# A change to a kernel

A Trainium2 kernel in raw Bass. Each change is traced through the code before it is run; then its result is given, and at the end why.

## The inputs

From the reference program:

~~~python
D_MODEL = 1024
BATCH = 1
SEQ = 512
DEPTH = 1
N_MIXERS = 2
HEAD_DIM = 64
MIX_WIDTH = 3 * D_MODEL // 4
MEM_WIDTH = D_MODEL - MIX_WIDTH
MEM_HEADS = 4
MEM_HEAD_DIM = MEM_WIDTH // MEM_HEADS
MEM_TOKENS = 256
RWKV_HEADS = MIX_WIDTH // HEAD_DIM
DECAY_LORA = 64
ICLR_LORA = 64
GATE_LORA = 128
RWKV_COLS = 3 * MIX_WIDTH + DECAY_LORA + ICLR_LORA + GATE_LORA
RWKV_IN = RWKV_COLS + MEM_WIDTH
DIFF_HEADS = MIX_WIDTH // (2 * HEAD_DIM)
DIFF_IN = 3 * MIX_WIDTH + MEM_WIDTH
D_FF = 4 * D_MODEL
N_RWKV_LAYERS = (DEPTH + N_MIXERS - 1) // N_MIXERS
N_DIFF_LAYERS = DEPTH // N_MIXERS
Q_BLOCK = 128
RMS_EPS = 1e-6
GN_EPS = 64e-5
GRID_W = 64
NA_HEADS = 8
NA_KH_MAX = 8
NA_KW = 16
NA_QCB = NA_KW
NA_SPAN = 2 * NA_KW
SW_HEADS = 8
SW_KV_HEADS = 2
SW_WINDOW = 128
SW_BLOCK = 128
T5_BUCKETS = 32
T5_MAX_DIST = 128
FFN_HIDDEN = -(-8 * D_MODEL // (3 * 256)) * 256
A_W = NA_HEADS * HEAD_DIM
B_QW = SW_HEADS * HEAD_DIM
B_KVW = SW_KV_HEADS * HEAD_DIM
IN_WIDTH = sum(IN_WIDTHS)
def setup_inputs(seed=0):
    out = dict(first_inputs(seed))
    for name, value in second_inputs(seed + 1).items():
        if name != "x":
            out[name + "_2"] = value
    return out
def setup_inputs(seed=0):
    import zlib
    import numpy as np
    out = dict(_drawn_inputs(seed))
    spreads = {}
    factors = {'mem_norm_g': 8.0,
     'mem_q_norm_g': 8.0,
     'mem_k_norm_g': 8.0,
     'rw_w2': 5.353,
     'rw_a0': 3.283,
     'rw_k_k': 2.709,
     'rw_lnx_b': 8.0,
     'norm_mix_2': 5.753,
     'q_norm_a_2': 8.0,
     'k_norm_a_2': 8.0,
     'rpb_a_2': 8.0,
     'q_norm_b_2': 8.0,
     'k_norm_b_2': 8.0,
     'sink_b_2': 8.0,
     't5_table_2': 8.0,
     'norm_ffn_2': 8.0}
    for name, (base, spread) in spreads.items():
        noise = np.random.default_rng([zlib.crc32(name.encode()), seed]).standard_normal(out[name].shape)
        drawn = base * np.exp(spread * noise) if base else spread * noise
        out[name] = jnp.asarray(drawn.astype(out[name].dtype))
    for name, factor in factors.items():
        out[name] = (out[name] * factor).astype(out[name].dtype)
    return out
~~~

## The kernel

This version passes the check below. Parts that the changes do not touch are left out, as marked.

~~~python
import itertools
import numpy as np
import concourse.bass as bass
from concourse import mybir
F = mybir.dt.float32
R = mybir.dt.float32r
ALU = mybir.AluOpType
ACT = mybir.ActivationFunctionType
AXX = mybir.AxisListType.X
T = 512
# ... lines 11 to 17 stand in the diff
DECAY = 0.6065306597126334
RMS_EPS = 1e-6
GN_EPS = 64e-5
NW = 3
SINGLE = {3: 3, 29: 4}
QUERIES = ("qm", "qa", "qb")
CONSTS = [("bd64", 128), ("mean", 128), ("ident", 128), ("cent", 128),
          ("mneg", 64), ("mpos", 64), ("inclneg", 64), ("inclpos", 64),
          ("level", 64 * 5), ("first", 64), ("firstt", 64), ("same", 64), ("scan", 512), ("rmseps", 1), ("gneps", 1)]
VECS = [("gmem", 8), ("gmix", 8), ("gffn", 8), ("mu", 20), ("w0", 6), ("a0", 6), ("kk", 6),
        ("ka", 6), ("rk", 6), ("lng", 6), ("lnb", 6), ("gmix2", 8), ("gffn2", 8), ("mq", 1),
        ("mk", 1), ("qa", 1), ("ka2", 1), ("qb", 1), ("kb", 1), ("sink", 8)]
def offsets(table):
    at, out = 0, {}
    for name, n in table:
        out[name] = (at, n)
        at += n
    return out, at
C_AT, NCST = offsets(CONSTS)
V_AT, NVEC = offsets(VECS)
NDER = 20 + 6 + 3 + 12 + 8 + 80
A_SPAN, A_KIND = (0, 64, 192, 256), (0, 1, 1, 2)
def b_span(n):
    return max(0, n - 1), min(4, n + 2)
class Plan:
    def __init__(self):
        self.steps, self.totals, self.numbers = [], {}, {}
    def count(self, kind, *key):
        self.totals[kind] = self.totals.get(kind, 0) + 1
        self.numbers[(kind, *key)] = self.totals[kind]
    def step(self, kind, *key):
        self.steps.append((kind, *key))
        self.count(kind, *key)
class Slots:
    def __init__(self, n):
        self.held, self.last, self.i = [False] * n, [None] * n, 0
        self.at, self.before = {}, {}
    def take(self, user):
        k = self.i
        while self.held[k]:
            k = (k + 1) % len(self.held)
            assert k != self.i
        self.i = (k + 1) % len(self.held)
        self.held[k] = True
        self.at[user], self.before[user] = k, self.last[k]
        self.last[k] = user
    def give(self, user):
        self.held[self.at[user]] = False
    def keep(self, k, user):
        assert not self.held[k]
        self.held[k] = True
        self.at[user], self.before[user] = k, self.last[k]
class Tile:
    def __init__(self, kind, key, unit, ver, ks, n, j0, js):
        self.kind, self.key, self.unit, self.ver, self.ks, self.n = kind, key, unit, ver, list(ks), n
        self.cols = [(j0 + (i if js is None else js[i])) * 128 for i in range(len(self.ks))]
class Sets:
    def __init__(self, n, single):
        self.at, self.before, self.nth = [], [], []
        last, uses, turn = {}, {}, 0
        for u in range(n):
            if u in single:
                k = single[u]
            else:
                k, turn = turn % NW, turn + 1
            uses[k] = uses.get(k, 0) + 1
            self.at.append(k)
            self.before.append(last.get(k))
            self.nth.append(uses[k])
            last[k] = u
def run(gen):
    for _ in gen:
        pass
def turns(*gens):
    gens = list(gens)
    while gens:
        for g in list(gens):
            try:
                yield next(g)
            except StopIteration:
                gens.remove(g)
# ... lines 99 to 114 left out
def weave(main, filler, per):
    due = 0.0
    for weight in main:
        due += per * (weight or 1)
        while due >= 1:
            due -= 1
            next(filler, None)
def blend(main, filler, per):
    due = 0.0
    for room in main:
        due += per * room
        while due > 0:
            took = next(filler, None)
            if took is None:
                break
            due -= took
# ... lines 131 to 134 left out
def spaced(gen, took):
    for _ in gen:
        yield took
def make_plan(units):
    plan = Plan()
    step, count = plan.step, plan.count
# ... lines 141 to 147 left out
    state = {"loads": 0, "splits": 0, "units": 0, "lo": "wlo", "ahead": 1, "held": None}
# ... lines 149 to 153 left out
    def loads(n):
        while state["loads"] < n:
            step("load", state["loads"])
            state["loads"] += 1
    def splits(n, more=True):
        while state["splits"] < min(n, len(units)):
            u = state["splits"]
            if more:
                loads(min(u + NW, len(units)))
            plan.numbers[("lo", u)] = state["lo"]
            step("split", u)
            count(state["lo"], u)
            state["splits"] += 1
    def unit(name):
        u = state["units"]
        assert units[u][0] == name, (units[u][0], name)
        state["units"] += 1
        splits(u + state["ahead"])
# ... lines 172 to 182 left out
    def tile(kind, key, name, ver, ks, n=T, j0=0, keep=None, hold=None, js=None, last=True,
             own=False):
# ... lines 185 to 188 left out
        plan.tiles.append(Tile(kind, key, u, ver, ks, n, j0, js))
# ... lines 190 to 192 left out
        if own:
            M.take(("own", t))
# ... lines 195 to 215 left out
        elif kind == "res" and key[0] is not None:
# ... lines 217 to 222 left out
        if own:
            M.give(("own", t))
        if kind in ("wa", "gd", "slab"):
            if state["held"] is None:
                shift(t)
            else:
                state["held"].append(t)
# ... lines 230 to 261 left out
        if kind == "res" and key[0] is not None:
# ... lines 263 to 273 left out
    def around(g1, g2, mid):
# ... lines 275 to 279 left out
        run(mid)
        run(g1)
        run(g2)
# ... lines 283 to 285 left out
    firsts = [tile(kind, key, ("rw", m), "x", range(8), own=kind == "slab")
# ... lines 287 to 320 left out
    run(first_norm)
    state["held"] = held = []
    for n, g in enumerate(firsts):
        run(g)
# ... lines 325 to 328 left out
    state["held"] = None
    state["ahead"] = NW
    def mem_projections():
        for i in range(2):
            k = tile("km", (i,), ("memk", i), "mem", range(8), n=256)
            yield from itertools.islice(k, 5)
            run(mem_rows)
            yield from k
# ... lines 337 to 350 left out
    def mem_attention():
        def item(n):
# ... lines 353 to 360 left out
            yield from rounds(SOFT_ROUNDS)
# ... lines 362 to 371 left out
        yield from pipeline([item(n) for n in range(8)])
    def projection(p, i):
        state["held"] = held = []
        yield from couples(tile("slab", (p, i), ("rw", 6 * i + p), "x", range(8)))
        state["held"] = None
# ... lines 377 to 389 left out
    def bonus(p):
        step("bo", p)
        ftmp.give(("sq", p))
        yield 1.0
    def ahead(p):
# ... lines 395 to 397 left out
        yield from rates(p)
        yield from k
# ... lines 400 to 408 left out
        yield from r
# ... lines 410 to 416 left out
        yield from v
    def inverse(p):
        two("xm", p)
        yield 1.4
        two("sb", p)
        yield 0.9
        two("na", p)
        yield 0.7
        for kind in ("nb", "vn", "kn"):
            bank(kind, p)
            yield 0.7
        two("sk", p)
        step("ai", p)
        yield 1.0
        for l in range(1, len(LEVELS)):
            if l == 3:
                two("gv", p)
                yield 0.7
            two("t1", p, l)
            if l > 1:
                two("xt", p, l - 1)
            yield 1.6
            if l < len(LEVELS) - 1:
                two("xu", p, l)
                yield 1.4
        bank("yu", p)
        yield 1.2
    def states(p, room=0.2):
        two("uw", p)
        yield 1.0
        two("pd", p)
        yield 0.5
        two("phi", p)
        yield 0.6
        two("yo1", p)
        yield 0.6
        for ch in range(1, NC - 1):
            step("st", p, ch)
            yield room
        bank("yo2", p)
        yield 0.9
    def tail(p):
        step("gsq", p)
        yield 0
        bank("root", "t", p)
        yield 0.9
        yield 0
        bank("tn", p)
        yield 0.5
        yield 0
        bank("tg", p)
        yield 1.0
        step("tlo", p)
        count("Ulo", "mix", p)
        yield 0
    def values_and_queries():
        yield from projection(0, 2)
        for i in range(2):
            yield from couples(tile("qm", (i,), ("rw", 20 + i), "x", range(8)))
    mem_rows = norm(("m",))
    def between():
        square(0)
        yield
        yield
        run(rates(0))
        yield
        yield
        decays(0)
        yield
        for j in range(2):
            step("row", "m", j)
        yield
        step("exps", 0)
        step("kf", 0)
        yield
        yield
        bank("root", "f", 0)
        yield
        next(mem_rows)
        yield
        yield
        bank("kk", 0)
        yield
    filler = between()
    weave(spaced(values_and_queries(), 1), filler, 1)
    run(filler)
    run(mem_projections())
    flush()
    flush()
    state["ahead"] = NW - 1
    state["lo"] = "wlo_pool"
    mem_att = mem_attention()
    mix_order = (0, 1, 2, 3, 4, 6, 7, 5)
    for p in range(NP - 1):
        gens = [itertools.chain(bonus(p), *((states(p - 1), tail(p - 1)) if p else ())), ahead(p + 1)]
# ... lines 512 to 531 stand in the diff
        if ahead_of:
            around(gens.pop(0), gens.pop(0), ahead_of.pop())
        for g in gens:
            run(g)
    for c in range(4):
        tiles(tile("ff1", (c, i), ("f1", 8 * c + i), "gffn", range(8)) for i in range(8))
        for i in range(8):
            run(tile("res", ("gmix2" if c == 3 else None, i), ("f2", c, i), ("glu1", c), range(8)))
    ahead_of.append(norm(("n", "gmix2")))
    tiles(tile("qa", (i,), ("wi", i), "gmix2", range(8)) for i in range(4))
    for i in range(4):
        run(tile("ka", (i,), ("wi", 4 + i), "gmix2", range(8)))
    for j in range(4):
        M.take(("va", j))
    for u in range(4):
        w = unit(("va", u))
        plan.unit_end[w] = ("va", u)
        step("va", u, w)
    step("vaout")
    for j in range(4):
        M.give(("va", j))
    for i in range(4):
        run(tile("qb", (i,), ("wi", 12 + i), "gmix2", range(8)))
    run(tile("kb", (), ("wi", 16), "gmix2", range(8)))
    run(tile("vb", (), ("wi", 17), "gmix2", range(8)))
    def attention(ab):
        left = [4] * 4
        def item(hp, j):
            n = 16 * ab + 4 * hp + j
            for i in range(2):
                M.take(("as", n, i))
            step("as", n)
            for i in range(2):
                M.give(("as", n, i))
            yield
            step("an", n)
            if ab == 0 and hp < 3 and j != 1:
                step("bias", 0, hp + 1, A_KIND[j])
            elif ab == 0 and hp == 3 and j >= 2:
                step("bias", 1, j - 2, 0)
            elif ab and j == 3 and hp < 2:
                step("bias", 1, hp + 2, 0)
            yield from rounds(SOFT_ROUNDS)
            for i in range(ab + 1):
                M.take(("at", n, i))
            step("at", n)
            for i in range(ab + 1):
                M.give(("at", n, i))
            yield
            step("av", n)
            left[hp] -= 1
            if not left[hp]:
                step("ahi", 4 * ab + hp)
                yield
                yield
                step("alo", 4 * ab + hp)
                count("Ulo", "att", 4 * ab + hp)
            yield
        yield from pipeline([item(hp, j) for hp in range(4) for j in range(4)])
    def some_gates(ids):
        for i in ids:
            yield from tile("g", (i,), ("wi", 18 + i), "gmix2", range(8))
    for kind in range(3):
        step("bias", 0, 0, kind)
    M.keep(4, ("odd",))
    state["lo"] = "wlo_pool"
    filler = some_gates(range(8))
    weave(attention(0), filler, FILL_A)
    run(filler)
    def branch_a():
        for m in range(4):
            hold = []
            yield from tile("ga", (2 * m,), ("ba", m), "att", range(4), hold=hold, last=False)
            yield from tile("ga", (2 * m + 1,), ("ba", m), "att", range(4), j0=4, keep=hold[0])
    def side_b():
        yield from some_gates(range(8, 10))
        yield from branch_a()
        yield from some_gates(range(10, 16))
    filler = side_b()
    weave(attention(1), filler, FILL_B)
    run(filler)
    flush()
    flush()
    for m in range(4):
        hold = []
        run(tile("both", (2 * m,), ("bb", m), "att", range(4, 8), hold=hold, last=False))
        run(tile("both", (2 * m + 1,), ("bb", m), "att", range(4, 8), j0=4, keep=hold[0]))
    state["lo"] = "wlo"
    for i in range(8):
        run(tile("res", ("gffn2", i), ("wo2", i), "y2", range(8)))
    ahead_of.append(norm(("n", "gffn2")))
    for c, n in enumerate((8, 8, 6)):
        tiles(tile(kind, (c, i), (w, 8 * c + i), "gffn2", range(8)) for i in range(n)
              for w, kind in (("fg", "gate"), ("fu", "up")))
        for i in range(8):
            run(tile("last" if c == 2 else "res", (None, i), ("fd", c, i), ("glu", c), range(n)))
            if c == 2:
                step("out", i)
    assert state["units"] == len(units)
# ... lines 631 to 652 left out
def block_program(nc, xT, memT, wts, vecs, cst, w2a2, g2, biasA, biasB, xN, memN, out, units):
# ... lines 654 to 675 left out
    Wraw = [sb(f"Wraw{i}", [128, 1024]) for i in range(NW)]
    Wsp = [(sb(f"Whi{i}", [128, 1024], R), sb(f"Wlo{i}", [128, 1024], R)) for i in range(NW)]
# ... lines 678 to 689 left out
    bonus3 = [sb(f"bonus{i}", [128, T]) for i in range(3)]
# ... lines 691 to 767 left out
    def acts(ver):
        if ver == "mem":
            return memHhi, memHlo
        if ver in ("mix", "att", "gffn2") or ver[0] == "glu1":
# ... lines 772 to 775 left out
    S = {n: nc.alloc_semaphore("s_" + n) for n in (
# ... lines 777 to 784 left out
        "bk x0 y0 ai zsq bonus mmax mrec pn hkb amax aexp arec an sqr gated gact gsig sig act resq "
# ... lines 786 to 790 left out
    def bank_of(t):
        return MB[plan.M.at["own", t]] if ("own", t) in plan.M.at else D[t % 2]
    def out_of(user):
# ... lines 794 to 807 left out
        if kind == "own":
# ... lines 809 to 838 left out
    def tensor_program(e):
# ... lines 840 to 851 left out
        def written(ver, k):
            if ver == "mem":
                w.wait_ge(S["mlo"], N("mlo", "mem", k))
            elif ver == "mix" and k >= 6:
                w.wait_ge(S["umem"], N("mpv_lo", k - 6))
            elif ver in ("mix", "att", "gffn2") or ver[0] == "glu1":
# ... lines 858 to 860 left out
        def d_free(t):
            if ("own", t) in plan.M.at:
                bank("own", t)
                return
            before = [x for x in range(t % 2, t, 2) if ("own", x) not in plan.M.at]
# ... lines 866 to 960 left out
        def bonus(p):
            w.wait_ge(S["rk"], N("kk", p))
            if p >= 2:
                w.wait_ge(S["st_out"], N("st", p - 2, NC - 2))
            mm(OB[:], c("bd64"), ftmp[plan.F.at["sq", p]][:], True, True).then_inc(S["bo"])
# ... lines 966 to 1096 left out
        def state_step(p, ch):
# ... lines 1098 to 1100 left out
            if ch == 1:
                if p:
                    w.wait_ge(S["st_out"], N("st", p - 1, NC - 2))
                w.wait_ge(S["bo_out"], min(p + 2, NP))
# ... lines 1105 to 1208 left out
        steps = {"mm": weight_block, "vmm": vm_block, "va": va_block, "root": root, "rs": norm_rows,
                 "hn": head_rows, "kk": key_rows, "tn": group_rows, "sg": decay, "ta": rate, "bo": bonus,
# ... lines 1211 to 1234 left out
        before = plan.F.before[user]
# ... lines 1236 to 1244 left out
        before = ring.before[user]
# ... lines 1246 to 1275 left out
    own = {}
    def number(kind, key):
        own[kind] = own.get(kind, 0) + 1
        plan.numbers[(kind, *key)] = own[kind]
# ... lines 1280 to 1284 left out
    for s in plan.steps:
# ... lines 1286 to 1292 left out
        if x.kind == "res" and x.key[0] is not None:
            number("sqr", x.key)
            if x.key[1]:
                number("sqr_add", x.key)
                sq_adds[x.key[0]] = own["sqr_add"]
# ... lines 1298 to 1305 left out
    def rs_of(t):
# ... lines 1307 to 1311 left out
        return RSb, ("n", "gmix2" if x.ver == "gmix2" else "gffn" if x.ver == "gffn" else "gffn2")
    def vector_program(e):
        w = Waits(e)
        turn = [0]
        def own(instruction):
# ... lines 1317 to 1348 left out
        def root(kind, *key):
# ... lines 1350 to 1360 left out
            if kind == "f":
                own(e.tensor_scalar(x, x, 1e-12, None, ALU.max))
# ... lines 1363 to 1367 left out
            own(e.reciprocal(x, x))
# ... lines 1369 to 1380 left out
        def evict(t):
# ... lines 1382 to 1403 left out
            elif x.kind in ("res", "last"):
# ... lines 1405 to 1408 left out
                if x.ver == "mix":
# ... lines 1410 to 1416 left out
            elif x.kind == "ff1":
                z = tmp_of(("raw", t))
                tmp_free(w, ("raw", t))
                norm_ready(w, ("n", "gffn"))
# ... lines 1421 to 1486 left out
        def bonus(p):
            w.wait_ge(S["bo"], p + 1)
            w.wait_ge(S["shift"], N("shift", slab_tile[p, 2]))
            if p >= 3:
                w.wait_ge(S["bonus"], p - 2)
            e.scalar_tensor_tensor(bonus3[p % 3][:], OB[:], 64.0, v_[:], ALU.mult, ALU.mult).then_inc(S["bo_out"])
# ... lines 1493 to 1588 left out
        def group_rows(p):
# ... lines 1590 to 1594 left out
            e.scalar_tensor_tensor(y2, y2, v("lnb", p), bonus3[p % 3][:], ALU.add, ALU.add).then_inc(S["bonus"])
        def gate_rows(p):
            w.wait_ge(S["tg"], p + 1)
            w.wait_ge(S["bonus"], p + 1)
# ... lines 1599 to 1615 left out
        def mem_scores(n):
# ... lines 1617 to 1621 left out
            own(p)
# ... lines 1623 to 1631 left out
        def mem_turn(n):
            w.wait_ge(S["mt"], n + 1)
            w.wait_ge(S["mv"], n - 1)
            if n < 2:
                w.wait_ge(S["bk"], NP)
                w.wait_ge(S["bt"], 2 * NP)
# ... lines 1638 to 1642 left out
        def scores(n):
# ... lines 1644 to 1663 left out
            own(e.tensor_reduce(x[:, 0:2], s[:, 0:2 * width].rearrange("p (h x) -> p h x", h=2), AXX, ALU.max))
# ... lines 1665 to 1667 left out
            else:
                h = 2 * hp
                own(e.scalar_tensor_tensor(x[:, 2:4], x[:, 0:2], -1.0, nsink[:, h:h + 2], ALU.mult, ALU.min))
                own_ready()
                e.tensor_tensor(x[:, 6:8], x[:, 2:4], vec("sink")[:, h:h + 2], ALU.add).then_inc(S["amax"])
        def weights(n):
            x = st[n % 4]
            w.wait_ge(S["aexp"], n + 1)
            if n >= 16:
                own(e.tensor_tensor(x[:, 4:6], x[:, 4:6], x[:, 6:8], ALU.add))
# ... lines 1678 to 1705 left out
        steps = {"split": split, "x": token, "mx": mem_token, "root": root, "rs": norm_rows, "evict": evict,
                 "shift": shift, "cum": cumulate, "kk": key_rows, "bo": bonus, "ops": operands, "xm": first_scores, "sb": score_b,
# ... lines 1708 to 1717 left out
    def va_parts(j):
        outs = [(va[j][:], 0, 128)]
        if j < 3:
            outs.append((vs[j][0:64, :], 64, 128))
        if j:
            outs.append((vs[j - 1][64:128, :], 0, 64))
        return outs
    def scalar_program(e):
        w = Waits(e)
        def split(u):
# ... lines 1728 to 1731 left out
            if k == 4:
                w.wait_ge(S["yo1"], NP - 1)
                w.wait_ge(S["phi"], NP - 1)
# ... lines 1735 to 1774 left out
        def evict(t):
            x = tiles[t]
            n = x.n
            if x.kind in ("ga", "last", "vb") or x.kind == "res" and x.key[0] is None:
# ... lines 1779 to 1800 left out
            elif x.kind == "res":
# ... lines 1802 to 1828 left out
        def gained(ver, i):
# ... lines 1830 to 1838 left out
            else:
                to = accb
                if ver != "gffn":
                    w.wait_ge(S["spread_out"], N("spread", "rs", "n", {"gmix2": "gffn", "gffn2": "gmix2"}[ver]))
# ... lines 1843 to 1882 left out
            def step(p):
                w.wait_ge(S[kind], p + 1)
                if p == 0:
                    mem_done(w)
                if p >= 2:
                    w.wait_ge(S[last], p - 1)
                e.activation(to(p % 2), stk(MB[plan.M.at[kind, p]]), ACT.Copy, scale=scale).then_inc(S[kind + "_out"])
            return step
        def by_heads(kind, to, n, last=None):
            def step(p, *l):
                w.wait_ge(S[kind], N(kind, p, *l))
                if last and p >= 2:
                    w.wait_ge(S[last], p - 1)
                if p == 0 and kind == "na":
                    mem_done(w)
                for h in range(2):
                    b = MB[plan.M.at[(kind, p, *l, h)]]
                    e.copy(of_head(to(p % 2), h)[:, :, n], blocks(b[:, 0:4 * (n.stop - n.start)],
                                                                   n.stop - n.start)).then_inc(S[kind + "_out"])
            return step
        def outputs_within(p):
            w.wait_ge(S["yo1"], p + 1)
            if p:
                w.wait_ge(S["Ulo"], N("Ulo", "mix", p - 1))
# ... lines 1907 to 1915 left out
        def mem_scores(n):
# ... lines 1917 to 1921 left out
            if n < 3:
                w.wait_ge(S["ar"], 2 * NP)
                w.wait_ge(S["rk"], N("kk", NP - 1))
                w.wait_ge(S["bt"], 2 * NP)
# ... lines 1926 to 2001 left out
    def pool_program(e):
        w = Waits(e)
        before = [None]
# ... lines 2005 to 2022 left out
        def evict(t):
            x = tiles[t]
            if x.kind == "res" and x.key[0] is not None and x.key[1]:
# ... lines 2026 to 2093 left out
    def sync_program(e):
        w = Waits(e)
        def load(u):
# ... lines 2097 to 2099 left out
            if k == 4:
                w.wait_ge(S["yo2"], NP - 1)
# ... lines 2102 to 2119 left out
        def residual_in():
            w.wait_ge(S["tile"], tile_n[slab_tile[NP - 1, 2]])
# ... lines 2122 to 2139 left out
        steps = {"load": load, "xload": token, "rowload": rows_in, "cload": constants_in, "memload": mem_in, "gateload": gates_in,
                 "Xload": residual_in,
# ... lines 2142 to 2163 left out
def unit_list():
    u = [(("rw", m), 1024) for m in (18, 19, 6, 0, 12, 20, 21)]
    u += [(("memk", i), 1024) for i in range(2)] + [(("memv", i), 1024) for i in range(2)]
    u += [(("rw", 6 * i + p), 1024) for p in range(1, NP) for i in (1, 0, 2)]
    u += [(("wo", i), 1024) for i in range(8)]
# ... lines 2169 to 2211 left out
def kernel(**inputs):
    import concourse.bacc as _bacc
    from concourse.bass_utils import run_bass_kernel_spmd as _run
# ... lines 2215 to 2221 left out
    def unit(name):
# ... lines 2223 to 2230 left out
        if kind == "wo":
# ... lines 2232 to 2257 left out
    vec = {"gmem": cols(a["mem_norm_g"]), "gmix": cols(a["norm_mix_g"]), "gffn": cols(a["norm_ffn_g"]),
# ... lines 2259 to 2297 left out
~~~

## The check

Each version is built for the chip and then run in the instruction-level simulator with its race detector on. The run must end, and the outputs must be finite and agree with the reference within bounds. A version can fail by a data race, a semaphore race, a deadlock, NaN or inf, wrong values, a read of memory that it has not written, or a refusal by the build. The simulator fills memory that was never written with NaN and refuses most reads of bytes that still belong to an earlier tile. The race detector takes semaphore waits and drains, with what follows from them, as order. Queue order serves between TensorE's matmuls and transposes, except in the row-tile case below; on another engine it does not order a compute instruction's write after an earlier compute instruction's read, whatever the distance. It also counts as data races, when nothing orders them, two engines on one PSUM bank and 32-partition quadrant, reads included; two matmuls from different row tiles of one tiling mode into one bank and quadrant; and two Pool instructions in which different Q7 cores both read or both write the same 16 partitions, the cores being counted from each operand's start partition. A wait on an engine's compute instruction covers its earlier compute instructions. Most reads of SBUF or PSUM bytes last written under another tensor's name are refused, padding included.

## Change 1, to the kernel above

~~~diff
--- before.py
+++ after.py
@@ -11,7 +11,7 @@
 NP = 6
 NC = 8
 FILL_LAST = 1.0
-FILL_PAIR = (1.05, 1.35, 1.35, 1.35, 1.35)
+FILL_PAIR = (1.05, 1.35, 1.35, 1.35, 1.35, 1.2)
 FILL_A, FILL_B = 3, 4.5
 SOFT_ROUNDS = 2
 LEVELS = (1, 2, 4, 8, 16, 32)
@@ -512,20 +512,25 @@
         filler = turns(*gens)
         blend(inverse(p), filler, FILL_PAIR[p])
         run(filler)
-    outs = [tile("res", ("gffn", i), ("wo", i), "mix", mix_order, js=mix_order, own=i == 2) for i in range(3)]
+    outs = [tile("res", ("gffn", i), ("wo", i), "mix", mix_order, js=mix_order, own=i >= 2) for i in range(4)]
+    def early_blocks():
+        for g in outs[:2]:
+            yield from spaced(itertools.islice(g, 4), 0.8)
+    filler = turns(itertools.chain(bonus(NP - 1), states(NP - 2), tail(NP - 2)), mem_att, early_blocks())
+    blend(inverse(NP - 1), filler, FILL_PAIR[-1])
+    run(filler)
+    step("Xload")
     def beside():
-        yield from turns(itertools.chain(bonus(NP - 1), states(NP - 2), tail(NP - 2)), mem_att)
-        step("Xload")
         for i, g in enumerate(outs):
-            state["ahead"] = (NW - 1, NW, NW - 1)[i]
-            yield from spaced(itertools.islice(g, 7), 0.8)
-        state["ahead"] = NW - 1
+            state["ahead"] = min(NW - 1, NW + 1 - i)
+            yield from spaced(itertools.islice(g, 3 if i < 2 else 7), 0.8)
+        state["ahead"] = NW
     filler = beside()
-    blend(itertools.chain(inverse(NP - 1), states(NP - 1, 0.6), spaced(tail(NP - 1), 1)), filler, FILL_LAST)
+    blend(itertools.chain(states(NP - 1, 0.6), spaced(tail(NP - 1), 1)), filler, FILL_LAST)
     run(filler)
     state["lo"] = "wlo"
     for i in range(8):
-        run(outs[i] if i < 3 else tile("res", ("gffn", i), ("wo", i), "mix", range(8), own=i == 3))
+        run(outs[i] if i < 4 else tile("res", ("gffn", i), ("wo", i), "mix", range(8)))
     ahead_of = [norm(("n", "gffn"))]
     def tiles(gens):
         gens = list(gens)
~~~

### Trace

1. Hunks, in order.
 - `FILL_PAIR` gains a sixth entry, 1.2.
 - `outs` grows from three `res` tiles to four (`wo` 0 to 3), with `own=i >= 2`, so tiles 2 and 3 take M banks.
 - `early_blocks` issues the first 4 blocks of tiles 0 and 1 beside `inverse(NP - 1)`, together with `bonus(5)`, `states(4)`, `tail(4)` and `mem_att`. That filler is then drained, and `Xload` follows it.
 - `beside` now runs against `states(5)` and `tail(5)` only. It takes 3 more blocks of tiles 0 and 1 and 7 of tiles 2 and 3, with `ahead` set to `min(NW - 1, NW + 1 - i)` and finally to `NW` instead of `NW - 1`.
 - The final loop runs four prepared tiles, then four plain ones without `own`.

2. `FILL_PAIR`. The loop `for p in range(NP - 1)` uses indices 0 to 4, and the new call uses `[-1]`, which is 1.2. All five old uses keep their values. Closed.

3. Block counts. Is any block doubled or lost? `islice(g, 4)` takes exactly four yields, and later `islice(g, 3)` resumes the same generator, giving 7. The old code took 7 in one go. With `mix_order = (0, 1, 2, 3, 4, 6, 7, 5)`, the early four are k = 0 to 3, the next three are 4, 6, 7, and k = 5 is left for `run(outs[i])`. Tails 0 to 3 are emitted before the early blocks, tail 4 before the next three, tail 5 before the last. `written` waits on `Ulo` for k below 6 and on `umem` for 6 and 7. Closed by these waits.

4. M slots. `M.keep(4, ("odd",))` shows at least five slots. Tiles 2 and 3 hold one each during `states(5)` and `tail(5)`. If there are five, three remain, and the printed `two` and `bank` steps need two or one. `mem_att` is finished by then, since `run(filler)` drains it first. `take` asserts only when no slot is free. Tiles 0 and 1 stay on `D[t % 2]` with consecutive numbers, so on opposite D banks; tile 3 was `own` before as well, so `d_free` skips the same tiles. The slot count is left out, but nothing printed exceeds it.

5. Unit numbers. `unit_list` gives 7 + 4 + 15 = 26 units before `wo`, so `wo` i is unit 26 + i, and `SINGLE` sends unit 29 (`wo` 3) to set 4. The other sets follow a turn of three: 26 → 1, 27 → 2, 28 → 0, 30 → 1, 31 → 2, 32 → 0, 33 → 1, 34 → 2, 35 → 0, 36 → 1, 37 → 2.

6. Early loads. Does load 29 block the sync queue too soon? With `ahead` 2, unit 26 calls `splits(28)`, and split 27 calls `loads(30)`, so load 29 comes no later than there. It waits `S["yo2"]` at 5, which is pair 4, emitted by `states(4)` in the same filler. Unit 27 calls `splits(29)`, so split 28 needs load 28, which precedes load 29 in the queue. Nothing PE runs before `yo2` of pair 4 needs load 29 or a later one: split 29 is emitted only in `beside`. No cycle. `state_step` for pair 4 waits `bo_out` at 6, and `bonus(5)` stands ahead of `states(4)` in its chain. Closed.

7. Set reuse with several open tiles. In `beside`, `ahead` is 2, 2, 2, 1. Tile 2 is unit 28 and calls `splits(30)`, adding split 29 into set 4 after its `yo1` and `phi` waits at 5. Tile 3 is unit 29 and calls `splits(30)`, adding nothing. Split 30 (set 1, still held by unit 26) is therefore not queued while tile 0 is open. Closed by the value 1.

8. `Xload`. It waits for the tile of slab (5, 2), which belongs to `ahead(5)` and is emitted during p = 4. It now stands behind load 29 in the sync queue, whose `yo2` arrives without `Xload`. Further waits at 2122 to 2139 are left out. Nothing printed makes it unsafe.

9. The last `ahead`. The old code left 2 for everything after; the new leaves 3, and no later printed line sets it again. Is 3 safe for sequential tiles? Unit 30 calls `splits(33)`: splits 30, 31, 32 reuse the sets of 26, 27, 28, whose tiles have been completely issued. Unit 31 adds split 33 over unit 30, also finished. For sequential tiles split u + 2 reuses the set of u − 1. Closed for `wo`, the gates and the `va` steps.

10. Is 3 safe in `around`, which holds two tiles open? `tiles` calls `around(gens.pop(0), gens.pop(0), ahead_of.pop())` for the first two `ff1` tiles, units 34 and 35. The function ends `run(mid)`, `run(g1)`, `run(g2)`, so g1 still has something to emit after the norm; its opening lines, which presumably start g1 and g2, are left out.
 - Unit 34 calls `splits(37)`: split 36, set 1 being free of unit 33.
 - Unit 35 calls `splits(38)`: split 37 into set 2, whose `before` is unit 34, still open as g1.
 With the old 2, unit 35 called `splits(37)` and stopped at split 36. So the change queues a split that must await the end of a tile still under way. The wait itself is in left-out lines of `split`, but `Sets.before` exists to name that previous user.

11. Does that wait close a cycle? `split` is in the step tables of the vector and scalar programs. The Trainium skill states that those engines' queues are strict FIFO, so steps behind split 37 stand still until g1's last matmul. The norm `mid` has `rs` and `root` steps in the vector program and matching PE steps. If g1's last block follows the norm on PE, then PE waits for the norm's root, the root stands behind split 37, and split 37 waits for g1's last block. Each waits for the next for ever. The same shape recurs at `qa` 0 and 1 and at the first `gate`/`up` pair, both through `ahead_of`.

12. What would break the cycle? If the omitted lines issue all eight blocks of g1 before the norm's dependent PE work, or start the norm's vector steps before g2, split 37 could pass. The earlier use of partial tiles (seven blocks, then the remainder) suggests a held-back block, but it is not printed.

13. Weighing. The early blocks, set 4 and `Xload` close on printed waits. The fault met first is the `ahead` of 3 carried into `around`, where split u + 3 targets the set of the open tile u. It rests partly on omitted lines, so it is likely rather than certain. The forecast is a deadlock at the first `ff1` pair.

Verdict before the run: it deadlocks (chance of passing: 42 in 100).

### Result

The version passed the check. It also gave the right result on a Trainium2 chip.

## Why change 1 passed

A near version deadlocked:

~~~text
DeadlockException: Deadlock detected!
simulate(): machine quiescent with 7 timeline(s) still parked — deadlock:
  Core 0: DVE waits for PE, PE waits for DVE.
  Core 0: DVE is stuck at I-3811 (TensorTensor, kernel.py:1511): s_xm (Sem147) is 5 and must be >= 6. PE I-8943 (Matmult, kernel.py:847) would add 1, but comes 16 instructions after I-8927, where PE is stuck; 1 more instruction would add to it.
  Core 0: PE is stuck at I-8927 (EventSemaphore, just before kernel.py:847): s_t1_out (Sem188) is 50 and must be >= 69. DVE I-3871 (TensorTensor, kernel.py:1556) would add 1, but comes 41 instructions after I-3811, where DVE is stuck; 19 more instructions would add to it.
[cut]
~~~

From that version to this one:

~~~diff
--- before.py
+++ after.py
@@ -12,5 +12,5 @@
 NC = 8
 FILL_LAST = 1.0
-FILL_PAIR = (1.05, 1.35, 1.35, 1.35, 1.35)
+FILL_PAIR = (1.05, 1.35, 1.35, 1.35, 1.35, 1.2)
 FILL_A, FILL_B = 3, 4.5
 SOFT_ROUNDS = 2
@@ -527,5 +527,5 @@
         state["ahead"] = NW
     filler = beside()
-    blend(itertools.chain(inverse(NP - 1), states(NP - 1, 0.6), spaced(tail(NP - 1), 1)), filler, FILL_LAST)
+    blend(itertools.chain(states(NP - 1, 0.6), spaced(tail(NP - 1), 1)), filler, FILL_LAST)
     run(filler)
     state["lo"] = "wlo"
~~~

The call that could most easily have broken is `inverse(NP - 1)`. It moved into `blend(inverse(NP - 1), filler, FILL_PAIR[-1])`, so the later blend must no longer contain it. It reads `itertools.chain(states(NP - 1, 0.6), spaced(tail(NP - 1), 1))`, so pair 5 is inverted once.

The rule is in the code: `count` writes `self.numbers[(kind, *key)] = self.totals[kind]`, and `Slots.take` overwrites `at` and `before` for a repeated user. A step emitted twice under one key leaves the second occurrence's number for both.

The near version kept `inverse(NP - 1)` in both blends. `t1` runs for l = 1 to 5, and its count is 50 after five pairs, ten a pair. One inversion of pair 5 ends at 60. The message asks for 69 and lists 1 + 19 further additions, ending at 70, a doubled pair 5. `s_xm` likewise could reach 7.

PE at I-8927 thus waits for a `t1_out` of the second copy before pair 5's first `xm`, while DVE at I-3811 waits for that `xm`. The bank's overwritten `before` is the likely source of this wait; those lines are left out. Here the numbers stay unique. The added 1.2 does not bear on it: without it `FILL_PAIR[-1]` is 1.35, and either value only sets how fast `blend` advances the filler, which cannot take `t1` past 60.

The trace in hindsight. Step 11 went wrong: "Each waits for the next for ever." It assumed that g1's last block follows the norm's dependent PE work and that split 37 is queued ahead of the norm's vector steps. Neither order is printed. Step 10's set arithmetic does recount (34 and 37 both fall in set 2), but it names a buffer reuse, not a cycle. The printed `ff1` eviction calls `norm_ready(w, ("n", "gffn"))`, which shows that the norm is awaited there at eviction. It gives no matmul waiting for that norm. The passing run refutes the predicted deadlock, and with it the two recurrences that step 11 names and the "fault met first" on which step 13 rests its forecast; which left-out line breaks the cycle is not shown.

No step traced the moved `inverse(NP - 1)`. Step 1 noted that `beside` runs against `states(5)` and `tail(5)` only, and no later step counted how often each kind is emitted. Comparing the two blends with `count` would have shown that risk and its closure. Steps 2, 3 and 7 stand.

To carry over. When a generator that emits numbered steps is moved between blends, check that each (kind, key) is still emitted exactly once, because a second emission overwrites the wait numbers and bank records of the first. A reused buffer is a deadlock only once the queue order that closes the cycle is established.
